# A change to a kernel

A Trainium2 kernel in Tile. Each change is traced through the code before it is run; then its result is given, and at the end why.

## The inputs

From the reference program:

~~~python
D_MODEL = 1024
BATCH = 1
SEQ = 256
DEPTH = 2
N_HEADS = 16
N_KV_HEADS = 4
HEAD_DIM = D_MODEL // N_HEADS
GROUP = N_HEADS // N_KV_HEADS
QKV_DIM = (N_HEADS + 2 * N_KV_HEADS) * HEAD_DIM
ROT_DIM = HEAD_DIM // 4
ROPE_THETA = 500000.0
MOBA_BLOCK = 256
MOBA_TOPK = 3
MOBA_QCHUNK = 16
SWA_WINDOW = 128
D_FF = 3584
N_EXPERTS = 8
TOP_K = 2
PLE_DIM = 256
LN_EPS = 1e-5
N_EVEN = (DEPTH + 1) // 2
N_ODD = DEPTH // 2
kernel_name = "moba_swa_sink_deepnorm_moe_hybrid"
_drawn_inputs = setup_inputs
def setup_inputs(seed: int = 0) -> dict:
    key = jax.random.key(seed)
    ks = jax.random.split(key, 20)
    f32 = jnp.float32
    beta = (8.0 * DEPTH) ** -0.25
    def nrm(k, shape, fan_in, scale=1.0):
        return jax.random.normal(k, shape, f32) * (scale * fan_in ** -0.5)
    x = jax.random.normal(ks[0], (BATCH, SEQ, D_MODEL), f32)
    p = jax.random.normal(ks[1], (DEPTH, BATCH, SEQ, PLE_DIM), f32)
    positions = jnp.broadcast_to(jnp.arange(SEQ, dtype=jnp.int32)[None, :], (BATCH, SEQ))
    w_qkv = nrm(ks[2], (DEPTH, D_MODEL, QKV_DIM), D_MODEL)
    w_o = nrm(ks[3], (DEPTH, N_HEADS * HEAD_DIM, D_MODEL), N_HEADS * HEAD_DIM, beta)
    ln_mix_g = 1.0 + 0.05 * jax.random.normal(ks[4], (DEPTH, D_MODEL), f32)
    ln_mix_b = 0.02 * jax.random.normal(ks[5], (DEPTH, D_MODEL), f32)
    ln_ffn_g = 1.0 + 0.05 * jax.random.normal(ks[6], (DEPTH, D_MODEL), f32)
    ln_ffn_b = 0.02 * jax.random.normal(ks[7], (DEPTH, D_MODEL), f32)
    sinks = 0.5 * jax.random.normal(ks[8], (N_ODD, N_HEADS), f32)
    w_ffn_gate = nrm(ks[9], (N_EVEN, D_MODEL, D_FF), D_MODEL)
    w_ffn_up = nrm(ks[10], (N_EVEN, D_MODEL, D_FF), D_MODEL)
    w_ffn_down = nrm(ks[11], (N_EVEN, D_FF, D_MODEL), D_FF, beta)
    w_router = nrm(ks[12], (N_ODD, D_MODEL, N_EXPERTS), D_MODEL)
    w_exp_gate = nrm(ks[13], (N_ODD, N_EXPERTS, D_MODEL, D_FF), D_MODEL)
    w_exp_up = nrm(ks[14], (N_ODD, N_EXPERTS, D_MODEL, D_FF), D_MODEL)
    w_exp_down = nrm(ks[15], (N_ODD, N_EXPERTS, D_FF, D_MODEL), D_FF, beta)
    w_ple_proj = nrm(ks[16], (DEPTH, PLE_DIM, D_MODEL), PLE_DIM, 0.5)
    w_ple_gate = nrm(ks[17], (DEPTH, D_MODEL, D_MODEL), D_MODEL)
    return {"x": x, "p": p, "positions": positions, "w_qkv": w_qkv, "w_o": w_o,
            "ln_mix_g": ln_mix_g, "ln_mix_b": ln_mix_b, "ln_ffn_g": ln_ffn_g, "ln_ffn_b": ln_ffn_b,
            "sinks": sinks, "w_ffn_gate": w_ffn_gate, "w_ffn_up": w_ffn_up, "w_ffn_down": w_ffn_down,
            "w_router": w_router, "w_exp_gate": w_exp_gate, "w_exp_up": w_exp_up, "w_exp_down": w_exp_down,
            "w_ple_proj": w_ple_proj, "w_ple_gate": w_ple_gate}
def setup_inputs(seed=0):
    import zlib
    import numpy as np
    out = dict(_drawn_inputs(seed))
    spreads = {}
    factors = {'sinks': 8.0}
    for name, (base, spread) in spreads.items():
        noise = np.random.default_rng([zlib.crc32(name.encode()), seed]).standard_normal(out[name].shape)
        drawn = base * np.exp(spread * noise) if base else spread * noise
        out[name] = __import__('jax').numpy.asarray(drawn.astype(out[name].dtype))
    for name, factor in factors.items():
        out[name] = (out[name] * factor).astype(out[name].dtype)
    return out
~~~

## The kernel

This version passes the check below. Parts that the changes do not touch are left out, as marked.

~~~python
import math
from contextlib import ExitStack, contextmanager
import numpy as np
import concourse.bass as bass
import concourse.tile as tile
from concourse import mybir
from concourse._compat import with_exitstack
from concourse.masks import make_identity
F32 = mybir.dt.float32
F32R = mybir.dt.float32r
BF16 = mybir.dt.bfloat16
I32 = mybir.dt.int32
U32 = mybir.dt.uint32
AF = mybir.ActivationFunctionType
ALU = mybir.AluOpType
AX = mybir.AxisListType
PSUM = bass.MemoryType.PSUM
P = 128
D = 1024
S = 256
NT = S // P
KD = D // P
NH, NKV, DH = 16, 4, 64
NQ = NH * DH
NK = NKV * DH
QKV = NQ + 2 * NK
ROT = DH // 4
HALF = ROT // 2
THETA = 500000.0
DFF = 3584
NE = 8
PLE = 256
DEPTH = 2
EPS = 1e-5
ALPHA = (2.0 * DEPTH) ** 0.25
NEG = -1e30
CB = 512
NFC = DFF // CB
C = 128
XHL = True
Z = True
EARLY = 3, 4
@with_exitstack
def trunk(ctx: ExitStack, tc: tile.TileContext, a: dict, out: bass.AP):
    nc = tc.nc
    const = ctx.enter_context(tc.tile_pool(name="const", bufs=1))
    act = ctx.enter_context(tc.tile_pool(name="act", bufs=1))
    wraw = ctx.enter_context(tc.tile_pool(name="wraw", bufs=1))
    whl = ctx.enter_context(tc.tile_pool(name="whl", bufs=1))
    ps = ctx.enter_context(tc.tile_pool(name="ps", bufs=1, space=PSUM))
    def acc_bank(name):
        return ps.tile([P, CB], F32, tag="acc", bufs=4, name=name)
    def gu_bank(name):
        return ps.tile([P, CB], F32, tag="gu", bufs=2, name=name)
    def tr_bank(name):
        return ps.tile([P, CB], F32, tag="tr", bufs=2, name=name)
    def dram(t, offset, ap):
        return bass.AP(tensor=t.tensor, offset=t.offset + offset, ap=ap)
    xring = ctx.enter_context(tc.tile_pool(name="xring", bufs=1))
    standing = [(wraw, "raw", 3)], [(whl, "", 4)]
    second = [(xring, "xraw", 2)], [(xring, "x", 1)]
    rings, used = {}, {}
    def use_rings(raw, hl):
        rings["raw"], rings["hl"] = raw, hl
        used["n"] = 0
        for kind in rings:
            for _, tag, size in rings[kind]:
                used[kind, tag] = list(range(used["n"] - 1000, used["n"] - 1000 + size))
                used["n"] += size
    def ring_slot(kind, tag=None):
        z = min((z for z in rings[kind] if tag in (None, z[1])), key=lambda z: used[kind, z[1]][0])
        used["n"] += 1
        used[kind, z[1]] = used[kind, z[1]][1:] + [used["n"]]
        return z
    use_rings(*standing)
    def w_load(src, row0, nk, width, col0, cols, name, parts=1):
        pool, tag, size = ring_slot("raw")
        raw = pool.tile([P, 2048], F32, tag=tag, bufs=size, name=f"raw_{name}")
        m = nk // parts
        for i in range(parts):
            nc.sync.dma_start(
                raw[:, i * m * cols:(i + 1) * m * cols].rearrange("p (k c) -> p k c", c=cols),
                dram(src, (row0 + i * m * P) * width + col0, [[width, P], [P * width, m], [1, cols]]),
            )
        return raw, nk, cols, name
    def w_parts(loaded, piece, tag=None):
        raw, nk, cols, name = loaded
        pool, tag, size = ring_slot("hl", tag)
        hi = pool.tile([P, 2048], F32R, tag=tag + "hi", bufs=size, name=f"hi_{name}")
        lo = pool.tile([P, 2048], F32R, tag=tag + "lo", bufs=size, name=f"lo_{name}")
        n = nk * cols
        pieces = [slice(i * piece, (i + 1) * piece) for i in range(n // piece)]
        def high(i):
            cs = pieces[i]
            nc.scalar.activation(hi[:, cs], raw[:, cs], AF.Copy)
        def low(i):
            cs = pieces[i]
            nc.vector.tensor_tensor(lo[:, cs], raw[:, cs], hi[:, cs].bitcast(F32), op=ALU.subtract)
        return (hi[:, :n].rearrange("p (k c) -> p k c", c=cols),
                lo[:, :n].rearrange("p (k c) -> p k c", c=cols)), high, low
    def w_split(loaded, piece=1024, tag=None):
        unit, high, low = w_parts(loaded, piece, tag)
        for i in range(loaded[1] * loaded[2] // piece):
            high(i)
            low(i)
        return unit
    def w_unit(*args, piece=1024):
        return w_split(w_load(*args), piece)
    def mm3(o, xh, xl, wh, wl, start, stop):
        nc.tensor.matmul(o, xh, wh, start=start, stop=False)
        nc.tensor.matmul(o, xh, wl, start=False, stop=False)
        nc.tensor.matmul(o, xl, wh, start=False, stop=stop)
    def split_psum(hi, lo, src):
        nc.scalar.activation(hi, src, AF.Copy)
        nc.vector.tensor_tensor(lo, src, hi.bitcast(F32), op=ALU.subtract)
    @contextmanager
    def in_order(engines=("PE", "DVE", "Activation", "Pool")):
        traced = nc.cur_bb.bb.instructions
        start = len(traced)
        yield
        for e in engines:
            last = None
            for ins in traced[start:]:
                if ins.engine == getattr(mybir.EngineType, e):
                    if last is not None:
                        tc.add_manual_dep(ins, last.name, mybir.DependencyInfo(
                            mybir.DependencyClass.NoSync, mybir.DependencyReason.DATA), reason="in_order")
                    last = ins
    x = []
    for t in range(NT):
        x.append(act.tile([P, D], F32, tag=f"x{t}", name=f"x_in{t}"))
    def x_load(t):
        nc.sync.dma_start(x[t], a["x"][0, t * P:(t + 1) * P, :])
    x_load(0)
    ident = const.tile([P, P], F32, name="ident")
    make_identity(nc, ident)
    identb = const.tile([P, P], BF16, name="identb")
    nc.vector.tensor_copy(identb, ident)
    m_own = const.tile([P, P], BF16, name="m_own")
# ... lines 140 to 143 left out
    for i in range(DEPTH):
        m = const.tile([P, 2, P], BF16, name=f"m_two{i}")
# ... lines 146 to 149 left out
        nc.gpsimd.affine_select(m[:, 1, :], m[:, 1, :], pattern=[[-1, P]],
                                compare_op=ALU.is_ge, fill=NEG, base=0, channel_multiplier=1)
        m_two.append(m)
    mhalf = const.tile([P, 1], F32, name="mhalf")
    nc.vector.memset(mhalf, -0.5)
    inv = (np.float32(1.0) / np.power(np.float32(THETA), np.arange(0, ROT, 2, dtype=np.float32) / np.float32(ROT))).astype(np.float32)
    invt = const.tile([P, NT, HALF], F32, name="invt")
    for j in range(HALF):
        nc.vector.memset(invt[:, :, j:j + 1], float(inv[j]))
    cosd = const.tile([P, NT, 2, HALF], F32, name="cosd")
    sinn = const.tile([P, NT, 2, HALF], F32, name="sinn")
    def rope_tables():
        posi = const.tile([P, NT], I32, name="posi")
        nc.sync.dma_start(posi, a["positions"].rearrange("b (t p) -> p (b t)", p=P))
        posf = const.tile([P, NT], F32, name="posf")
        nc.vector.tensor_copy(posf, posi)
        ang = const.tile([P, NT, HALF], F32, name="ang")
        nc.vector.tensor_tensor(ang, invt, posf[:, :, None].to_broadcast([P, NT, HALF]), op=ALU.mult)
        w = [const.tile([P, NT, HALF], F32, name=f"rw{i}") for i in range(4)]
# ... lines 169 to 171 left out
        def cut(v, bits):
            m, e = math.frexp(v)
            return math.ldexp(math.floor(m * 2.0 ** bits), e - bits)
# ... lines 175 to 195 left out
    def transposed(xt, t, name, bank=None):
        hi, lo = x_parts(t, name)
        for h in range(2):
            transpose_half(xt, hi, lo, h, (bank or tr_bank)(f"pt_{name}{t}{h}"))
        return hi, lo
    def x_parts(t, name):
        b = act.tile([P, 2, KD, P], F32R, tag=f"xT{t}", name=f"xT_{name}{t}")
        return b[:, 0], b[:, 1]
    def transpose_half(xt, hi, lo, h, pt):
        for k in range(4):
            nc.tensor.transpose(pt[:, k * P:(k + 1) * P], xt[:, (4 * h + k) * P:(4 * h + k + 1) * P], ident)
        v = pt.rearrange("p (k t) -> p k t", k=4)
        split_psum(hi[:, 4 * h:4 * h + 4, :], lo[:, 4 * h:4 * h + 4, :], v)
    def ln_params(g, b, i):
        ln = act.tile([P, 2, D], F32, tag="ln", name="ln")
        for m, v in enumerate((g, b)):
            nc.sync.dma_start(ln[:, m], dram(v, i * D, [[0, P], [1, D]]))
        return ln[:, 0], ln[:, 1]
    def ln_tiles(t):
        return (act.tile([P, 2, nc.vector.BN_STATS_DIM], F32, tag=f"st{t}", name="st"),
                act.tile([P, 4], F32, tag=f"mv{t}", name="mv"))
    def ln_stats(st, z, c):
        nc.vector.bn_stats(st[:, c, :], z[:, c * CB:(c + 1) * CB])
    def ln_scale(st, mv):
        nc.vector.bn_aggr(mv[:, 0:2], st.rearrange("p a b -> p (a b)"))
        nc.vector.tensor_scalar(mv[:, 2:3], mv[:, 1:2], EPS, None, op0=ALU.add)
        nc.gpsimd.tensor_tensor(mv[:, 3:4], mv[:, 2:3], mhalf, op=ALU.pow)
    def ln_center(z, xo, mv, lg, cs):
        nc.vector.scalar_tensor_tensor(xo[:, cs], z[:, cs], mv[:, 0:1], lg[:, cs], op0=ALU.subtract, op1=ALU.mult)
    def ln_shift(xo, mv, lb, cs):
        nc.vector.scalar_tensor_tensor(xo[:, cs], xo[:, cs], mv[:, 3:4], lb[:, cs], op0=ALU.mult, op1=ALU.add)
    halves = [slice(c * CB, (c + 1) * CB) for c in range(2)]
    def layer_norm(z, lg, lb, xo, t):
        st, mv = ln_tiles(t)
        for c in range(2):
            ln_stats(st, z, c)
        ln_scale(st, mv)
        for cs in halves:
            ln_center(z, xo, mv, lg, cs)
            ln_shift(xo, mv, lb, cs)
    def new_x(t, name):
        return act.tile([P, D], F32, tag=f"x{t}", name=f"{name}{t}")
    def ple_operands(i):
        pv = act.tile([P, NT, 2, P], F32, tag="z0", name=f"p{i}")
        w = act.tile([P, NT, 2, 2, P], F32R, tag="z1", name=f"pT{i}")
        nc.sync.dma_start(pv, a["p"][i, 0].rearrange("(t q) (k c) -> q t k c", t=NT, k=2))
        for t in range(NT):
            pt = tr_bank(f"plt{i}{t}")
            for k in range(2):
                nc.tensor.transpose(pt[:, k * P:(k + 1) * P], pv[:, t, k, :], ident)
            split_psum(w[:, t, 0], w[:, t, 1], pt[:, :2 * P].rearrange("p (k t) -> p k t", k=2))
        return [(w[:, t, 0], w[:, t, 1]) for t in range(NT)]
    def ple_proj(i, pT, unit):
        wh, wl = unit
        pj = {}
        for t in range(NT):
            for c in range(2):
                b = acc_bank(f"pj{i}{t}{c}")
                for k in range(2):
                    cs = slice(c * CB, (c + 1) * CB)
                    mm3(b, pT[t][0][:, k, :], pT[t][1][:, k, :], wh[:, k, cs], wl[:, k, cs], k == 0, k == 1)
                s = act.tile([P, CB], F32, tag=f"pj{t}{c}", name=f"pj{t}{c}")
# ... lines 258 to 260 left out
    def mixer(i, x, xT, rest=None):
        odd = i % 2 == 1
        with tc.tile_pool(name=f"mix{i}", bufs=1, reuse_waits="tile") as mp:
            wq, wo = a["w_qkv"], a["w_o"]
            kT = []
            for h in range(2):
                b = xring.tile([P, 2, 2, 2, S], F32R, tag="xraw", bufs=2, name=f"kT{h}")
                kT.append((b[:, 0], b[:, 1]))
            kzb = xring.tile([P, 2048], F32, tag="xhi", bufs=1, name="kz")
            rtmp = kzb[:, 1536:1792].rearrange("p (t h a d) -> p t h a d", t=NT, h=8, a=2)
            kzb = kzb[:, :1536].rearrange("p (t g d) -> p t g d", t=NT, g=NKV)
            kz = [kzb[:, t] for t in range(NT)]
            qTb = xring.tile([P, NT, 2, 4, P], F32R, tag="xlo", bufs=1, name="qT")
            v = mp.tile([P, NT, NK], F32, name="v")
            for t in range(NT):
                nc.gpsimd.memset(kz[t], 0.0)
            if odd:
                sk = mp.tile([P, NH], F32, name="sk")
                nc.sync.dma_start(sk, dram(a["sinks"], (i // 2) * NH, [[0, P], [1, NH]]))
            def q_units(j):
                src = dram(wq, i * D * QKV, [[1, 1]])
                return [w_unit(src, h * 4 * P, 4, QKV, j * CB, CB, f"qkv{i}{j}{h}", piece=512) for h in range(2)]
            def project(j, us, t):
                b = gu_bank(f"qkv{i}{j}{t}")
                for k in range(KD):
                    wh, wl = us[k // 4]
                    mm3(b, xT[t][0][:, k, :], xT[t][1][:, k, :], wh[:, k % 4, :], wl[:, k % 4, :],
                        k == 0, k == KD - 1)
                return b
            def rope(xv, nh, t, name):
                tmp = rtmp[:, t]
                r = xv[:, :, 0:ROT].rearrange("p h (a d) -> p h a d", a=2)
                for s in range(2):
                    nc.vector.tensor_tensor(
                        tmp[:, :nh, s, :], r[:, :, 1 - s, :],
                        sinn[:, t, None, s, :].to_broadcast([P, nh, HALF]), op=ALU.mult)
                for s in range(2):
                    nc.vector.tensor_tensor(
                        r[:, :, s, :], r[:, :, s, :],
                        cosd[:, t, None, s, :].to_broadcast([P, nh, HALF]), op=ALU.mult)
                nc.vector.tensor_tensor(r, r, tmp[:, :nh], op=ALU.add)
            def keys(t, kv):
                nc.vector.tensor_copy(kz[t][:, :, DH:2 * DH], kv[:, 0:NK].rearrange("p (g d) -> p g d", g=NKV))
                nc.scalar.activation(v[:, t, :], kv[:, NK:2 * NK], AF.Copy)
                rope(kz[t][:, :, DH:2 * DH], NKV, t, "k")
            def key_parts(h):
                kTh, kTl = kT[h]
                for t in range(NT):
                    pt = tr_bank(f"kt{i}{h}{t}")
                    for gg in range(2):
                        for b in range(2):
                            c0 = DH if b == 0 else 0
                            nc.tensor.transpose(pt[:, (2 * gg + b) * P:(2 * gg + b + 1) * P],
                                                kz[t][:, 2 * h + gg, c0:c0 + P], ident)
                    split_psum(kTh[:, :, :, t * P:(t + 1) * P], kTl[:, :, :, t * P:(t + 1) * P],
                               pt.rearrange("p (g b t) -> p g b t", g=2, b=2))
            aTs, qT, PT = {}, {}, {}
            def queries(h, t, bank):
                q = mp.tile([P, 8, DH], F32, tag="q", bufs=2, name="q")
                nc.scalar.activation(q.rearrange("p h d -> p (h d)"), bank, AF.Copy, scale=DH ** -0.5)
                rope(q, 8, t, "q")
                qTh, qTl = qTb[:, t, 0], qTb[:, t, 1]
                pt = tr_bank(f"qt{i}{h}{t}")
                for pr in range(4):
                    nc.tensor.transpose(pt[:, pr * P:(pr + 1) * P],
                                        q[:, 2 * pr:2 * pr + 2, :].rearrange("p h d -> p (h d)"), ident)
                split_psum(qTh, qTl, pt.rearrange("p (k t) -> p k t", k=4))
                qT[h, t] = qTh, qTl
            def scores(h, t, bank, pool):
# ... lines 330 to 346 left out
                sm = mp.tile([P, 3, 4], F32, tag="sm", bufs=4, name="sm")
                nm, su, rs = sm[:, 0, :hb], sm[:, 1, :hb], sm[:, 2, :hb]
                nc.vector.tensor_reduce(nm, s3, axis=AX.X, op=ALU.max, negate=True)
                if odd:
                    es = mp.tile([P, 4], F32, tag="es", bufs=4, name="es")
# ... lines 352 to 354 left out
                pm = mp.tile([P, CB], F32, tag="pm", bufs=2, name="pm")
# ... lines 356 to 367 left out
                w = mp.tile([P, 4, P], F32, tag="pT", bufs=4, name="pT")
                nc.scalar.copy(w.rearrange("p b t -> p (b t)"), pt)
                PT[h, t, bank] = w
            def values(h, t):
                hb = CB // ((t + 1) * P)
                if h == 0:
                    aTs[t] = [mp.tile([P, KD, P], F32R, name=f"aT{s}{t}") for s in "hl"]
# ... lines 375 to 386 left out
            def attend(h, t, pools):
                n = 2 * (t + 1)
                for bank in range(n):
                    scores(h, t, bank, pools[bank])
                values(h, t)
            warm = mp.tile([P, 1], F32, name="warm")
# ... lines 393 to 402 left out
            src = dram(wo, i * D * D, [[1, 1]])
            us = {(h, c): w_unit(src, h * 4 * P, 4, D, c * CB, CB, f"wo{i}{h}{c}")
                  for h in range(2) for c in range(2)}
            lg, lb = ln_params(a["ln_mix_g"], a["ln_mix_b"], i)
# ... lines 407 to 416 left out
            pj = ple_proj(i, pT, pp)
            attend(1, 0, [gu_bank] * 2)
            attend(1, 1, [gu_bank, gu_bank, acc_bank, acc_bank])
            xo, xT = [], []
            for t in range(NT):
                ob = [acc_bank(f"ob{i}{t}{c}") for c in range(2)]
                for h in range(2):
                    for c in range(2):
                        wh, wl = us[h, c]
                        for k in range(4):
                            mm3(ob[c], aTs[t][0][:, 4 * h + k, :], aTs[t][1][:, 4 * h + k, :],
                                wh[:, k, :], wl[:, k, :], h == 0 and k == 0, h == 1 and k == 3)
                z = residual(x, ob, t)
                xn = new_x(t, "xm")
                layer_norm(z, lg, lb, xn, t)
                xo.append(xn)
                xT.append(transposed(xn, t, f"b{i}"))
        return xo, xT, pj
    def buffers(fp):
        return {k: [fp.tile([P, CB], F32, name=f"{k}{n}") for n in range(2)] for k in ("sg", "h")}
    def gate_up(hb, wg, wu, off, f, toks, name, by_token=False, piece=1024):
        us = {}
        for m, w in (("g", wg), ("u", wu)):
            src = dram(w, off, [[1, 1]])
            us[m] = [w_unit(src, h * 4 * P, 4, DFF, f * CB, CB, f"{m}{name}{f}{h}", piece=piece) for h in range(2)]
        order = [(m, n) for m in "gu" for n in range(len(toks))]
        if by_token:
            order.sort(key=lambda v: v[1])
        sg, hs = {}, {}
        for m, n in order:
            xh, xl = toks[n]
            b = gu_bank(f"{m}{name}{f}{n}")
            for k in range(KD):
                wh, wl = us[m][k // 4]
                mm3(b, xh[:, k, :], xl[:, k, :], wh[:, k % 4, :], wl[:, k % 4, :], k == 0, k == KD - 1)
            if m == "g":
                sg[n] = hb["sg"][(f + n) % len(hb["sg"])]
                nc.scalar.activation(sg[n], b, AF.Silu)
            else:
                hs[n] = hb["h"][(f + n) % len(hb["h"])]
                nc.vector.tensor_tensor(hs[n], b, sg[n], op=ALU.mult)
        return hs
    def h_parts(fp, hv, name, bufs=2):
        pt = tr_bank(f"ht{name}")
        for j in range(4):
            nc.tensor.transpose(pt[:, j * P:(j + 1) * P], hv[:, j * P:(j + 1) * P], ident)
        return h_split(fp, pt, bufs)
    def h_split(fp, pt, bufs):
        hh = fp.tile([P, 4, P], F32R, tag="hTh", bufs=bufs, name="hTh")
        hl = fp.tile([P, 4, P], F32R, tag="hTl", bufs=bufs, name="hTl")
        split_psum(hh, hl, pt.rearrange("p (k t) -> p k t", k=4))
        return hh, hl
    def down_units(wd, off, f, name):
        src = dram(wd, off, [[1, 1]])
        return [w_unit(src, f * CB + h * 2 * P, 2, D, 0, D, f"d{name}{f}{h}") for h in range(2)]
    def down(ob, parts, us, f):
        for k in range(4):
            for c in range(2):
                down_step(ob, parts, us, f, k, c)
    def down_step(ob, parts, us, f, k, c, by_col=False):
        hh, hl = parts
        if by_col:
            wh, wl = (v[:, k, :] for v in us[c])
        else:
            wh, wl = (v[:, k % 2, halves[c]] for v in us[k // 2])
        mm3(ob[c], hh[:, k, :], hl[:, k, :], wh, wl, f == 0 and k == 0, f == NFC - 1 and k == 3)
    def residual(x, ob, t):
        z = act.tile([P, D], F32, tag=f"z{t}", name=f"z{t}")
        for c in range(2):
            cs = slice(c * CB, (c + 1) * CB)
            nc.vector.scalar_tensor_tensor(z[:, cs], x[t][:, cs], ALPHA, ob[c], op0=ALU.mult, op1=ALU.add)
        return z
    def dense_ffn(i, x, xT):
# ... lines 490 to 492 left out
        with tc.tile_pool(name=f"ffn{i}", bufs=1, reuse_waits="tile") as fp:
            use_rings(standing[0] + second[0], standing[1] + second[1] + [(fp, "y", 1)])
            hb = buffers(fp)
            ob = [[acc_bank(f"fo{i}{t}{c}") for c in range(2)] for t in range(NT)]
            prev = None
            for f in range(NFC):
                hs = gate_up(hb, a["w_ffn_gate"], a["w_ffn_up"], off, f, xT, f"f{i}", f in (0, NFC - 1))
                if prev is not None:
                    us = down_units(a["w_ffn_down"], off, f - 1, f"f{i}")
                    for t in range(NT):
                        down(ob[t], prev[t], us, f - 1)
                prev = [h_parts(fp, hs[t], f"{i}{f}{t}") for t in range(NT)]
            us = down_units(a["w_ffn_down"], off, NFC - 1, f"f{i}")
            xo = []
            for t in range(NT):
                down(ob[t], prev[t], us, NFC - 1)
                z = residual(x, ob[t], t)
                xn = new_x(t, "xf")
                layer_norm(z, lg, lb, xn, t)
                xo.append(xn)
            use_rings(*standing)
        return xo
    iota1 = const.tile([P, C], F32, name="iota1")
    nc.gpsimd.iota(iota1, pattern=[[1, C]], base=1, channel_multiplier=0, allow_small_or_imprecise_dtypes=True)
    iota8 = const.tile([P, NE], F32, name="iota8")
    nc.gpsimd.iota(iota8, pattern=[[1, NE]], base=0, channel_multiplier=0, allow_small_or_imprecise_dtypes=True)
    before = const.tile([P, P], BF16, name="before")
    nc.gpsimd.memset(before, 1.0)
    nc.gpsimd.affine_select(before, before, pattern=[[1, P]], compare_op=ALU.is_gt, fill=0.0,
                            base=0, channel_multiplier=-1)
    ones = const.tile([P, P], BF16, name="ones")
    nc.gpsimd.memset(ones, 1.0)
    def router_parts(j):
        wr = const.tile([P, KD, NE], F32, name="wr")
        nc.sync.dma_start(wr, a["w_router"][j].rearrange("(k p) e -> p k e", p=P))
        wrh = const.tile([P, KD, NE], F32R, name="wrh")
        wrl = const.tile([P, KD, NE], F32R, name="wrl")
        nc.scalar.activation(wrh, wr, AF.Copy)
        nc.vector.tensor_tensor(wrl, wr, wrh.bitcast(F32), op=ALU.subtract)
        return wrh, wrl
    def route(i, xT, rp, wrh, wrl):
        j = i // 2
        gates, pos1, selb = [], [], []
        pl = tr_bank("rl")
        for t in range(NT):
            for k in range(KD):
                o = pl[:NE, t * P:(t + 1) * P]
                nc.tensor.matmul(o, wrh[:, k, :], xT[t][0][:, k, :], start=k == 0 and t == 0, stop=False)
                nc.tensor.matmul(o, wrl[:, k, :], xT[t][0][:, k, :], start=False, stop=False)
            for k in range(KD):
                o = pl[:NE, t * P:(t + 1) * P]
                nc.tensor.matmul(o, wrh[:, k, :], xT[t][1][:, k, :], start=False, stop=k == KD - 1 and t == 1)
        lT = rp.tile([NE, NT * P], F32, name="lT")
        nc.vector.tensor_copy(lT, pl[:NE, :NT * P])
        pq = tr_bank("rt")
        for t in range(NT):
            nc.tensor.transpose(pq[:, t * P:t * P + NE], lT[:, t * P:(t + 1) * P], ident[:NE, :NE])
        for t in range(NT):
            lgt = rp.tile([P, NE], F32, name=f"lgt{t}")
            nc.vector.tensor_copy(lgt, pq[:, t * P:t * P + NE])
            mx = rp.tile([P, 8], F32, name=f"mx{t}")
            ix = rp.tile([P, 8], U32, name=f"ix{t}")
            nc.vector.max_with_indices(out_max=mx, out_indices=ix, in_=lgt)
            ixf = rp.tile([P, 2], F32, name=f"ixf{t}")
            nc.vector.tensor_copy(ixf, ix[:, 0:2])
            w = rp.tile([P, 4], F32, name=f"w{t}")
# ... lines 559 to 563 left out
            oh = rp.tile([P, 2, NE], F32, name=f"oh{t}")
            for s in range(2):
                nc.vector.tensor_scalar(oh[:, s, :], iota8, ixf[:, s:s + 1], None, op0=ALU.is_equal)
            sb = rp.tile([P, NE], BF16, name=f"sb{t}")
            nc.vector.tensor_tensor(sb, oh[:, 0, :], oh[:, 1, :], op=ALU.add)
            g = rp.tile([P, NE], F32, name=f"g{t}")
            nc.vector.tensor_scalar(g, oh[:, 0, :], w[:, 2:3], None, op0=ALU.mult)
            nc.vector.scalar_tensor_tensor(g, oh[:, 1, :], w[:, 3:4], g, op0=ALU.mult, op1=ALU.add)
            gates.append(g)
            selb.append(sb)
            pp = tr_bank(f"pp{t}")
            nc.tensor.matmul(pp[:, :NE], before, sb, start=True, stop=t == 0)
            if t == 1:
                nc.tensor.matmul(pp[:, :NE], ones, selb[0], start=False, stop=True)
            p1 = rp.tile([P, NE], F32, name=f"p1{t}")
            nc.vector.scalar_tensor_tensor(p1, pp[:, :NE], 1.0, sb, op0=ALU.add, op1=ALU.mult)
            pos1.append(p1)
        pc = tr_bank("cnt")
        for t in range(NT):
            nc.tensor.matmul(pc[:, :NE], ones, selb[t], start=t == 0, stop=t == NT - 1)
        most = rp.tile([P, 1], F32, name="most")
        nc.vector.tensor_reduce(most, pc[:, :NE], axis=AX.X, op=ALU.max)
        mosti = rp.tile([P, 1], I32, name="mosti")
        nc.vector.tensor_copy(mosti, most)
        return gates, pos1, mosti
    def moe(i, x, xT, router, pj):
        j = i // 2
        y = [act.tile([P, D], F32, tag=f"z{t}", name=f"y{t}") for t in range(NT)]
        with tc.tile_pool(name=f"route{i}", bufs=1, reuse_waits="tile") as rp:
            use_rings(standing[0] + second[0] + ([(rp, "zraw", 1)] if Z else []) + [(act, "ln", 1), (act, "xT1", 1)]
                      + ([] if XHL else [(xring, "xhi", 1), (xring, "xlo", 1)]), standing[1] + (second[1] if XHL else []))
            off = j * NE * D * DFF
            first = {m: [w_load(dram(w, off, [[1, 1]]), h * 4 * P, 4, DFF, 0, CB, f"{m}e00{h}") for h in range(2)]
                     for m, w in (("g", a["w_exp_gate"]), ("u", a["w_exp_up"]))}
            us0 = [w_split(v, 512) for v in first["g"]]
            first_u = [w_split(v, 512) for v in first["u"]]
            def first_gate(t):
                b = gu_bank(f"ge00{t}")
                gate_mm(b, xT[t], us0, range(KD))
                return b
            def h_buffers():
                b = act.tile([P, 2, CB], F32, tag="x0", name="sgh")
                return {"sg": [b[:, 0]], "h": [b[:, 1]]}
            early = []
            gb = [first_gate(0)]
            gates, pos1, most = route(i, xT, rp, *router)
            xs = []
            for t in range(NT):
                hi = rp.tile([P, D], F32R, name=f"xhi{t}")
                lo = rp.tile([P, D], F32R, name=f"xlo{t}")
                nc.scalar.activation(hi, x[t], AF.Copy)
                nc.vector.tensor_tensor(lo, x[t], hi.bitcast(F32), op=ALU.subtract)
                xs.append((hi, lo))
            gb.append(first_gate(1))
            for t in range(NT):
                nc.scalar.mul(y[t], x[t], ALPHA)
            hb = h_buffers()
            sg0 = act.tile([P, NT, CB], F32, tag="x1", name="sg0")
            for t in range(NT):
                nc.scalar.activation(sg0[:, t], gb[t], AF.Silu)
            def first_chunk(xe, pe):
                g = acc_bank("sgg")
                for t in range(NT):
                    nc.tensor.matmul(g, pe[t].bitcast(F32), sg0[:, t], start=t == 0, stop=t == NT - 1)
                nc.scalar.activation(hb["sg"][0], g, AF.Copy)
                b = gu_bank("ue00")
                gate_mm(b, xe, first_u, range(KD))
                nc.vector.tensor_tensor(hb["h"][0], b, hb["sg"][0], op=ALU.mult)
                return [hb["h"][0]]
            def slots(fp, e, p1):
                pe = []
                for t in range(NT):
                    q = fp.tile([P, C], F32R, tag=f"pe{t}", bufs=2, name=f"pe{t}")
                    nc.vector.tensor_scalar(q, iota1, p1[t][:, e:e + 1], None, op0=ALU.is_equal)
                    pe.append(q)
                return pe
            def slots_T(fp, e, pe):
                pt = tr_bank(f"ppt{e}")
                for t in range(NT):
                    nc.tensor.transpose(pt[:, t * P:(t + 1) * P], pe[t].bitcast(F32), ident)
                peT = fp.tile([P, NT, P], F32R, tag="peT", bufs=2, name="peT")
                nc.scalar.activation(peT.rearrange("p a b -> p (a b)"), pt[:, :NT * P], AF.Copy)
                return peT
            def gather(e, pe, s, b):
                g = b[s]
                for h in range(2):
                    pg = tr_bank(f"pg{e}{s}{h}")
                    for k in range(4):
                        ks = slice((4 * h + k) * P, (4 * h + k + 1) * P)
                        for t in range(NT):
                            nc.tensor.matmul(pg[:, k * C:(k + 1) * C], xs[t][s][:, ks], pe[t],
                                             start=t == 0, stop=t == NT - 1)
                    dst = g[:, 4 * h:4 * h + 4, :].rearrange("p k t -> p (k t)")
                    if s == 0:
                        nc.scalar.activation(dst, pg, AF.Copy)
                    else:
                        nc.vector.tensor_copy(dst, pg)
            def scatter_parts(fp, ob, c):
                o = act.tile([P, 2, CB], F32R, tag="x1", name="o")
                split_psum(o[:, 0], o[:, 1], ob[c])
                return o[:, 0], o[:, 1]
            def scatter_mm(sp, peT, parts, t):
                for n, o in enumerate(parts):
                    nc.tensor.matmul(sp, peT[:, t, :], o, start=n == 0, stop=n == 1)
            def scatter_add(sp, e, peT, parts, c, t):
                scatter_mm(sp, peT, parts, t)
                scatter_sum(sp, e, c, t)
            def scatter_sum(sp, e, c, t):
                nc.vector.scalar_tensor_tensor(y[t][:, halves[c]], sp, gates[t][:, e:e + 1], y[t][:, halves[c]],
                                               op0=ALU.mult, op1=ALU.add)
            def scatter(fp, e, ob, peT):
                for c in range(2):
                    parts = scatter_parts(fp, ob, c)
                    for t in range(NT):
                        scatter_add(tr_bank(f"sp{e}{c}{t}"), e, peT, parts, c, t)
            def experts(fp, p1, name, first=None):
                pe, peT = slots(fp, 0, p1), {}
                xe = x_parts(0, "e0")
                for s in range(2):
                    gather(0, pe, s, xe)
                peT[0] = slots_T(fp, 0, pe)
                prev = pend = None
                def finish(prev):
                    pe, pf, parts, ob = prev
                    us = down_units(a["w_exp_down"], (j * NE + pe) * D * DFF, pf, f"{name}{pe}")
                    down(ob, parts, us, pf)
                    return (pe, ob) if pf == NFC - 1 else None
                for e in range(NE):
                    off = (j * NE + e) * D * DFF
                    ob = [acc_bank(f"eo{name}{e}{c}") for c in range(2)]
                    for f in range(NFC):
                        if f == 0 and prev is not None:
                            pend = finish(prev)
                            prev = None
                        if first is not None and e == 0 and f == 0:
                            hs = first(xe, pe)
                        else:
                            hs = gate_up(hb, a["w_exp_gate"], a["w_exp_up"], off, f, [xe], f"{name}{e}")
                        if pend is not None:
                            scatter(fp, pend[0], pend[1], peT[pend[0]])
                            pend = None
                        if prev is not None:
                            pend = finish(prev)
                        if first is not None and e == NE - 1:
                            for m, at in enumerate(EARLY):
                                if f == at:
                                    if XHL:
                                        rings["hl"] = standing[1]
                                    else:
                                        rings["raw"] = [z for z in rings["raw"] if z[1] not in ("xhi", "xlo")]
                                    early.append(w_load(*ple_gate_blocks(i)[m]))
                                    rings["hl"] = standing[1] + second[1]
                                    used.setdefault(("hl", "x"), [0])
                                    early[m] = w_split(early[m], tag="x" if m == 0 else "")
                                    rings["hl"] = standing[1]
                        parts = h_parts(fp, hs[0], f"{name}{e}{f}", 1)
                        prev = (e, f, parts, ob)
                        if e + 1 < NE:
                            if f == 2:
                                pe = slots(fp, e + 1, p1)
                                peT[e + 1] = slots_T(fp, e + 1, pe)
                            if f == NFC - 1:
                                xe = x_parts(0, f"e{e + 1}")
                                for s in range(2):
                                    gather(e + 1, pe, s, xe)
                if first is not None:
                    return prev[2], prev[3], peT[NE - 1]
                pend = finish(prev)
                scatter(fp, pend[0], pend[1], peT[pend[0]])
            def last_down(b, parts, unit):
                for n, (m, w) in enumerate(((0, 0), (1, 0), (0, 1))):
                    for k in range(4):
                        nc.tensor.matmul(b, parts[m][:, k, :], unit[w][:, k, :], start=False, stop=n == 2 and k == 3)
            def ending(parts, ob, peT, oparts, sig):
                e, f = NE - 1, NFC - 1
                src = dram(a["w_exp_down"], (j * NE + e) * D * DFF, [[1, 1]])
                blocks = [(src, f * CB, 4, D, c * CB, CB, f"dl{c}") for c in range(2)]
                rings["raw"] = [z for z in rings["raw"] if z[1] not in ("ln", "xT1")]
                raws = [w_load(*b, parts=n) for b, n in zip(blocks, (1, 2))]
                lg, lb = ln_params(a["ln_ffn_g"], a["ln_ffn_b"], i)
                late = [w_load(*b) for b in ple_gate_blocks(i)[len(early):]]
                (st0, mv0), (st1, mv1) = (ln_tiles(t) for t in range(NT))
                xh = [x_parts(t, f"c{i}") for t in range(NT)]
                sp = [[tr_bank(f"sl0{c}") for c in range(2)], [gu_bank(f"sl1{c}") for c in range(2)]]
                with in_order():
                    ws = [w_split(raws[0], tag="")]
                    last_down(ob[0], parts, ws[0])
                    ws.append(w_split(raws[1], tag=""))
                    pg = [w_parts(r, CB, "") for r in late]
                    units = early + [p[0] for p in pg]
                    todo = [(m, n) for m in range(len(pg)) for n in range(4)]
                    def high(count):
                        for m, n in todo[:count]:
                            pg[m][1](n)
                        highs.extend(todo[:count])
                        del todo[:count]
                    def low(count):
                        for m, n in highs[:count]:
                            pg[m][2](n)
                        del highs[:count]
                    highs = []
                    o0 = oparts(ob, 0)
                    last_down(ob[1], parts, ws[1])
                    scatter_mm(sp[0][0], peT, o0, 0)
                    scatter_mm(sp[1][0], peT, o0, 1)
                    o1 = oparts(ob, 1)
                    scatter_sum(sp[0][0], e, 0, 0)
                    ln_stats(st0, y[0], 0)
                    scatter_add(sp[0][1], e, peT, o1, 1, 0)
                    scatter_mm(sp[1][1], peT, o1, 1)
                    high(8)
                    ln_stats(st0, y[0], 1)
                    ln_scale(st0, mv0)
                    xo = [new_x(t, "xf") for t in range(NT)]
                    for cs in halves:
                        ln_center(y[0], xo[0], mv0, lg, cs)
                        ln_shift(xo[0], mv0, lb, cs)
                    for h in range(2):
                        scatter_sum(sp[1][h], e, h, 1)
                        transpose_half(xo[0], *xh[0], h, tr_bank(f"c0{h}"))
                    for h in range(2):
                        ln_stats(st1, y[1], h)
                    high(8)
                    low(4)
                    ln_scale(st1, mv1)
                    b = [acc_bank(f"pl{c}") for c in range(2)]
                    gate_step(b[0], xh[0], units, 0, "hh hl lh".split(), True)
                    gate_step(b[0], xh[0], units, 1, "hh hl lh".split(), False, True)
                    s0 = gate_sigmoid(b[0], sig(0, 0))
                    gate_step(b[1], xh[0], units[2:], 0, "hh lh hl".split(), True)
                    for cs in halves:
                        ln_center(y[1], xo[1], mv1, lg, cs)
                        ln_shift(xo[1], mv1, lb, cs)
                    low(4)
                    for h in range(2):
                        transpose_half(xo[1], *xh[1], h, gu_bank(f"c1{h}"))
                    gate_step(b[1], xh[0], units[2:], 1, "hh lh hl".split(), False, True)
                    s1 = gate_sigmoid(b[1], sig(0, 1))
                    gate_out(xo, 0, halves[0], s0, pj[0, 0], True)
                    gate_out(xo, 0, halves[1], s1, pj[0, 1], True)
                    ple_token(xo, 1, xh[1], pj, units, sig, True)
                return lg, lb
            def finish(lg, lb, sig):
                us = [w_unit(*b) for b in ple_gate_blocks(i)]
                xo = [new_x(t, "xf") for t in range(NT)]
                for t in range(NT):
                    layer_norm(y[t], lg, lb, xo[t], t)
                for t in range(NT):
                    ple_token(xo, t, transposed(xo[t], t, f"c{i}"), pj, us, sig, True)
            with tc.tile_pool(name=f"moe{i}", bufs=1, reuse_waits="tile") as fp:
                def sig(t, c):
                    return fp.tile([P, CB], F32, tag=("hTh", "hTl")[c], bufs=1, name="sig")
                parts, ob, peT = experts(fp, pos1, "e", first_chunk)
                lns = ending(parts, ob, peT, lambda *v: scatter_parts(fp, *v), sig)
                with tc.If(nc.values_load(most[0:1, 0:1], min_val=0, max_val=S) > C):
                    use_rings(standing[0] + second[0], standing[1] + second[1])
                    hb = h_buffers()
                    pos2 = []
                    for t in range(NT):
                        q = fp.tile([P, NE], F32, name=f"pos2{t}")
                        nc.vector.tensor_scalar(q, pos1[t], float(C), None, op0=ALU.subtract)
                        pos2.append(q)
                    experts(fp, pos2, "m")
                    finish(*lns, sig)
            use_rings(*standing)
    def ple_gate_blocks(i):
        src = dram(a["w_ple_gate"], i * D * D, [[1, 1]])
        return [(src, h * 4 * P, 4, D, c * CB, CB, f"pg{i}{c}{h}") for c in range(2) for h in range(2)]
    def gate_mm(b, xT, units, ks):
        xh, xl = xT
        for u in range(2):
            steps = [k for k in ks if k // 4 == u]
            wh, wl = units[u]
            for k in steps:
                nc.tensor.matmul(b, xh[:, k, :], wh[:, k % 4, :], start=k == 0, stop=False)
                nc.tensor.matmul(b, xh[:, k, :], wl[:, k % 4, :], start=False, stop=False)
            for k in steps:
                nc.tensor.matmul(b, xl[:, k, :], wh[:, k % 4, :], start=False, stop=k == KD - 1)
    def gate_step(b, xT, units, u, kinds, first=False, last=False):
        for n, kind in enumerate(kinds):
            x, w = xT["hl".index(kind[0])], units[u]["hl".index(kind[1])]
            for k in range(4):
                nc.tensor.matmul(b, x[:, 4 * u + k, :], w[:, k, :], start=first and n == k == 0,
                                 stop=last and n == len(kinds) - 1 and k == 3)
    def gate_sigmoid(b, s):
        nc.scalar.activation(s, b, AF.Sigmoid)
        return s
    def gate_out(x, t, cs, s, pj, emit):
        nc.vector.tensor_tensor(s, s, pj, op=ALU.mult)
        nc.vector.tensor_tensor(x[t][:, cs], s, x[t][:, cs], op=ALU.add)
        if emit:
            nc.sync.dma_start(out[0, t * P:(t + 1) * P, cs], x[t][:, cs])
    def ple_token(x, t, xT, pj, us, sig, emit):
        for c in range(2):
            s = sig(t, c)
            parts = 2 if emit and (t, c) == (NT - 1, 1) else 1
            n = CB // parts
            for m in range(parts):
                b = acc_bank(f"pg{t}{c}{m}")[:, :n]
                cs = slice(m * n, (m + 1) * n)
                gate_mm(b, xT, [[w[:, :, cs] for w in u] for u in us[2 * c:2 * c + 2]], range(KD))
                gate_sigmoid(b, s[:, cs])
                gate_out(x, t, slice(c * CB + m * n, c * CB + (m + 1) * n), s[:, cs], pj[t, c][:, cs], emit)
    xT = [transposed(x[0], 0, "a")]
    def rest():
        x_load(1)
        xT.append(transposed(x[1], 1, "a"))
        rope_tables()
    for i in range(DEPTH):
        last = i == DEPTH - 1
        if i % 2:
            router = router_parts(i // 2)
        x, xT, pj = mixer(i, x, xT, None if i else rest)
        if last:
            moe(i, x, xT, router, pj)
        else:
# ... lines 880 to 882 left out
            for t in range(NT):
                ple_token(x, t, xT[t], pj, us, lambda t, c: act.tile([P, CB], F32, tag=f"z{t}", name="sig"), False)
            xT = [transposed(x[t], t, f"d{i}") for t in range(NT)]
_INS = ["x", "p", "positions", "w_qkv", "w_o", "ln_mix_g", "ln_mix_b", "ln_ffn_g", "ln_ffn_b", "sinks",
        "w_ffn_gate", "w_ffn_up", "w_ffn_down", "w_router", "w_exp_gate", "w_exp_up", "w_exp_down",
        "w_ple_proj", "w_ple_gate"]
def kernel(**inputs):
# ... lines 890 to 893 left out
    for name in _INS:
        v = np.ascontiguousarray(inputs[name])
        arrays[f"in_{name}_dram"] = v
        aps[name] = nc.dram_tensor(f"in_{name}_dram", v.shape, mybir.dt.from_np(v.dtype), kind="ExternalInput").ap()
    out = nc.dram_tensor("out_0_dram", (1, S, D), F32, kind="ExternalOutput").ap()
# ... lines 899 to 903 left out
~~~

## The check

Each version is built for the chip and then run in the instruction-level simulator with its race detector on. The run must end, and the outputs must be finite and agree with the reference within bounds. A version can fail by a data race, a semaphore race, a deadlock, NaN or inf, wrong values, a read of memory that it has not written, or a refusal by the build. The simulator fills memory that was never written with NaN and refuses most reads of bytes that still belong to an earlier tile. Tile gives a tile its slot at its first write; tiles of one tag take their slots in the order in which the code first writes them, while other ready work may be reordered; a deadlock over slots is found when the kernel is built.

## Change 1, to the kernel above

~~~diff
--- before.py
+++ after.py
@@ -39,6 +39,7 @@
 C = 128
 XHL = True
 Z = True
+SL = 2
 EARLY = 3, 4
 @with_exitstack
 def trunk(ctx: ExitStack, tc: tile.TileContext, a: dict, out: bass.AP):
@@ -716,6 +717,8 @@
                                     used.setdefault(("hl", "x"), [0])
                                     early[m] = w_split(early[m], tag="x" if m == 0 else "")
                                     rings["hl"] = standing[1]
+                        if first is not None and e == NE - 1 and f == NFC - 1:
+                            return hs[0], ob, peT[e]
                         parts = h_parts(fp, hs[0], f"{name}{e}{f}", 1)
                         prev = (e, f, parts, ob)
                         if e + 1 < NE:
@@ -726,15 +729,13 @@
                                 xe = x_parts(0, f"e{e + 1}")
                                 for s in range(2):
                                     gather(e + 1, pe, s, xe)
-                if first is not None:
-                    return prev[2], prev[3], peT[NE - 1]
                 pend = finish(prev)
                 scatter(fp, pend[0], pend[1], peT[pend[0]])
             def last_down(b, parts, unit):
                 for n, (m, w) in enumerate(((0, 0), (1, 0), (0, 1))):
                     for k in range(4):
                         nc.tensor.matmul(b, parts[m][:, k, :], unit[w][:, k, :], start=False, stop=n == 2 and k == 3)
-            def ending(parts, ob, peT, oparts, sig):
+            def ending(fp, h, ob, peT, oparts, sig):
                 e, f = NE - 1, NFC - 1
                 src = dram(a["w_exp_down"], (j * NE + e) * D * DFF, [[1, 1]])
                 blocks = [(src, f * CB, 4, D, c * CB, CB, f"dl{c}") for c in range(2)]
@@ -744,8 +745,11 @@
                 late = [w_load(*b) for b in ple_gate_blocks(i)[len(early):]]
                 (st0, mv0), (st1, mv1) = (ln_tiles(t) for t in range(NT))
                 xh = [x_parts(t, f"c{i}") for t in range(NT)]
-                sp = [[tr_bank(f"sl0{c}") for c in range(2)], [gu_bank(f"sl1{c}") for c in range(2)]]
+                sp = [[tr_bank(f"sl0{c}") for c in range(2)], [gu_bank(f"sl1{c}") for c in range(1 if SL == 2 else 2)]]
+                if SL == 2:
+                    sp[1].append(None)
                 with in_order():
+                    parts = h_parts(fp, h, f"e{e}{f}", 1)
                     ws = [w_split(raws[0], tag="")]
                     last_down(ob[0], parts, ws[0])
                     ws.append(w_split(raws[1], tag=""))
@@ -765,11 +769,17 @@
                     o0 = oparts(ob, 0)
                     last_down(ob[1], parts, ws[1])
                     scatter_mm(sp[0][0], peT, o0, 0)
-                    scatter_mm(sp[1][0], peT, o0, 1)
+                    if not SL:
+                        scatter_mm(sp[1][0], peT, o0, 1)
+                    scatter_sum(sp[0][0], e, 0, 0)
                     o1 = oparts(ob, 1)
-                    scatter_sum(sp[0][0], e, 0, 0)
                     ln_stats(st0, y[0], 0)
-                    scatter_add(sp[0][1], e, peT, o1, 1, 0)
+                    scatter_mm(sp[0][1], peT, o1, 0)
+                    if SL:
+                        scatter_mm(sp[1][0], peT, o0, 1)
+                    scatter_sum(sp[0][1], e, 1, 0)
+                    if SL == 2:
+                        sp[1][1] = tr_bank("sl11")
                     scatter_mm(sp[1][1], peT, o1, 1)
                     high(8)
                     ln_stats(st0, y[0], 1)
@@ -780,7 +790,7 @@
                         ln_shift(xo[0], mv0, lb, cs)
                     for h in range(2):
                         scatter_sum(sp[1][h], e, h, 1)
-                        transpose_half(xo[0], *xh[0], h, tr_bank(f"c0{h}"))
+                        transpose_half(xo[0], *xh[0], h, (gu_bank if SL == 2 and h == 0 else tr_bank)(f"c0{h}"))
                     for h in range(2):
                         ln_stats(st1, y[1], h)
                     high(8)
@@ -813,8 +823,8 @@
             with tc.tile_pool(name=f"moe{i}", bufs=1, reuse_waits="tile") as fp:
                 def sig(t, c):
                     return fp.tile([P, CB], F32, tag=("hTh", "hTl")[c], bufs=1, name="sig")
-                parts, ob, peT = experts(fp, pos1, "e", first_chunk)
-                lns = ending(parts, ob, peT, lambda *v: scatter_parts(fp, *v), sig)
+                h, ob, peT = experts(fp, pos1, "e", first_chunk)
+                lns = ending(fp, h, ob, peT, lambda *v: scatter_parts(fp, *v), sig)
                 with tc.If(nc.values_load(most[0:1, 0:1], min_val=0, max_val=S) > C):
                     use_rings(standing[0] + second[0], standing[1] + second[1])
                     hb = h_buffers()
~~~

### Trace

1. The hunks in order.
   - `SL = 2` is a new module constant.
   - In `experts`, at `e == NE - 1 and f == NFC - 1` with `first` set, the function returns `hs[0], ob, peT[e]` before `h_parts`. The old return of `prev[2], prev[3], peT[NE - 1]` is removed.
   - `ending` takes `fp, h` in place of `parts`.
   - `sp[1]` gets one gu bank, then `None`. `h_parts` now runs inside `in_order()` (tags `tr`, `hTh`, `hTl`).
   - The scatter block is reordered: `scatter_sum(sp[0][0])` comes earlier, the `sp[1][0]` matmuls move after the `sp[0][1]` matmuls, and `sp[1][1]` becomes `tr_bank("sl11")`.
   - The first `transpose_half` of token 0 uses a gu bank.
   - The call site passes `h` through.

2. The early return, last expert (e=7, f=6, since NFC = 3584/512 = 7). Is the down step of f=5 lost? Before the return, `if prev is not None: pend = finish(prev)` runs with `prev = (7, 5, parts, ob)`, so its 24 matmuls on `ob` are traced. `finish` returns None because 5 is not NFC-1. The EARLY loads sit at f=3 and f=4, before the return. The skipped code after it, `prev = ...` and the `e + 1 < NE` branch, would do nothing useful at e=7. In the second call, `experts(fp, pos2, "m")`, `first` is None, so neither return is taken and `finish(prev)` runs as before. `peT[e]` with e=7 equals `peT[NE - 1]`, written at e=6, f=2. Nothing is lost here.

3. Does `h` still hold its data when `ending` reads it? It is `hb["h"][0]`, half of a tile of act tag `x0`. The next tile of that tag is `xo[0] = new_x(0, "xf")`, first written by `ln_center(y[0], xo[0], ...)`, far after the transposes in `h_parts`. Between the return and `h_parts` only loads and tile() calls are traced. The read comes before the next owner, so this closes.

4. The tags of `h_parts(fp, h, ..., 1)`: `hTh` and `hTl` with one slot each. The previous holders are the f=5 parts, read by `down`, which is traced earlier. The later holders in `ending` are the `sig` tiles, first written after `last_down`. Order by first write is f=5 parts, these parts, `sig`; each release precedes the next need.

5. PSUM tag `tr`, two slots. `sl00` and `sl01` are made by tile() before `h_parts`, but a slot is given at first write. First-write order is `hte76`, `sl00`, `sl01`, `sl11`, `c01`. `hte76` takes slot A and is released after `split_psum`. `sl00` takes B. `sl01` takes A, available once the split has read it. `sl11` needs B, released after `scatter_sum(sp[0][0], e, 0, 0)`, which is now traced earlier. `c01` needs A, released after `scatter_sum(sp[0][1], e, 1, 0)`, traced earlier too. Banks close in the written order.

6. PSUM tag `gu`, two slots. The holders are the last gate and up banks of f=6, then `sl10`, `c00`, `c10`, `c11`. The gate bank is read by Silu and the up bank by the multiply, both before. `c10` needs the slot of `sl10`, read by `scatter_sum(sp[1][0], e, 0, 1)`, which stands before the token 1 transposes. `sp[1][1]` is no longer None when `scatter_mm(sp[1][1], peT, o1, 1)` runs, because `sp[1][1] = tr_bank("sl11")` is the line above. Closed.

7. The SBUF tiles of the scatter operands. `oparts` is `lambda *v: scatter_parts(fp, *v)`, and that function holds `o = act.tile([P, 2, CB], F32R, tag="x1", name="o")`. The pool is `act = ... tile_pool(name="act", bufs=1)` and the call gives no `bufs`, so tag `x1` has a single slot. `o0` and `o1` are two tiles of that one slot. `o1` is first written by the `nc.scalar.activation(hi, src, AF.Copy)` of its `split_psum`, and that write must wait until every reader of `o0` has run.

8. The readers of `o0`. Before the change they were `scatter_mm(sp[0][0], peT, o0, 0)` and `scatter_mm(sp[1][0], peT, o0, 1)`, both traced before `o1 = oparts(ob, 1)`. After the change, with SL = 2, `if not SL` is false, so only the first stands before `o1`. The second is under `if SL:` and follows `scatter_mm(sp[0][1], peT, o1, 0)`.
   - The PE order becomes: M1 `scatter_mm(sp[0][0], o0)`, M2 `scatter_mm(sp[0][1], o1)`, M3 `scatter_mm(sp[1][0], o0)`, M4 `scatter_mm(sp[1][1], o1)`.

9. Can the scheduler put M3 before M2 and so free the slot? M3 needs only `o0`, `peT` and the gu bank, all ready. But all four are inside `with in_order():`, whose default engines include "PE". For each PE instruction it calls `tc.add_manual_dep(ins, last.name, ...)` on the previous PE instruction in traced order. So M3 cannot be placed before M2. The pool-less SyncE is irrelevant here, and no block exit falls between the two.

10. The cycle, followed through. The Activation copy that first writes `o1` waits for the slot `x1`. The slot is released only after M3, the last reader of `o0`. M3 is chained behind M2. M2 reads `o1` through `o[:, 0]` and `o[:, 1]`, so it waits for that copy and for the DVE subtract. Copy → M3 → M2 → copy: nothing can start. Is there a second slot elsewhere? `standing`, `second` and the extra rings name `ln`, `xT1`, `zraw`, `xraw`, `x`, never `x1`, so none adds one. The other tenants of `x1`, `sg0` and `xo[1]`, only compete for it.

11. Remaining places, briefly. `scatter_sum(sp[0][0], e, 0, 0)` before `o1` reads only PSUM, gates and `y[0]`; its operands are legal on VectorE, with one tensor input in PSUM. The `c00` bank in gu is a full 2 KiB bank of the same shape as the tr bank, so `transpose_half` fits. `finish(*lns, sig)` still receives `lg, lb`. None of these would fail.

12. Weighing. The slots and bank orders close except for act tag `x1`, where one slot must serve two tiles whose lifetimes overlap by the PE order that `in_order` fixes. This holds on every schedule and does not depend on the omitted lines. Tile's slot allocation meets it when the kernel is built, before any value could go wrong or an earlier tile's bytes be read. The forecast is a deadlock over the slot of `o`.

Verdict before the run: it deadlocks (chance of passing: 4 in 100).

### Result

The version deadlocked.

~~~text
DeadlockException: Deadlock detected!
Tile o_12104 (needed by I-12105, InstActivation from kernel.py::115) is waiting for a slot of tag 'x1' of pool 'act' (bufs=1); all of that tag's slots are held by o_12086.
If the tiles on a line above must be live at the same time, raise bufs= for their tag or give some of them another tag.
  line 909, in kernel: with tile.TileContext(nc) as tc:
~~~

## Trying a fix

Steps 7 to 10 found this fault: `o_12086` is `o0`, holding the one slot of `x1` (bufs=1), and I-12105 is the Activation copy that first writes `o_12104`, which is `o1`. The repair keeps the new matmul order and gives `o1` the slot of tag `x0`.

~~~diff
--- before.py
+++ after.py
@@ -660,6 +660,6 @@
                     else:
                         nc.vector.tensor_copy(dst, pg)
-            def scatter_parts(fp, ob, c):
-                o = act.tile([P, 2, CB], F32R, tag="x1", name="o")
+            def scatter_parts(fp, ob, c, tag="x1"):
+                o = act.tile([P, 2, CB], F32R, tag=tag, name="o")
                 split_psum(o[:, 0], o[:, 1], ob[c])
                 return o[:, 0], o[:, 1]
@@ -773,5 +773,5 @@
                         scatter_mm(sp[1][0], peT, o0, 1)
                     scatter_sum(sp[0][0], e, 0, 0)
-                    o1 = oparts(ob, 1)
+                    o1 = oparts(ob, 1, "x0")
                     ln_stats(st0, y[0], 0)
                     scatter_mm(sp[0][1], peT, o1, 0)
~~~

`o0` and `o1` no longer compete. Tag `x0` goes from `sgh`, last read by the transposes of `h_parts`, to `o1`, then to `xo[0]`, whose first write stands after both matmul groups on `o1`. The tile fills the same 4 KiB per partition, so no space is added. The expert loop keeps `x1` through the default. The remaining risk is a second fault among the moved PSUM banks or the left-out lines, which looks small. Chance of passing: 90 in 100.

The patched version passed the check.

The run confirms that a separate slot for `o1` ends the deadlock, with the `SL = 2` banks and the new matmul order kept; it was not run on a chip. The patch cures the fault for the check. It gives up one overlap: the first `ln_center` into `xo[0]`, also of tag `x0`, now waits for `scatter_mm(sp[1][1], peT, o1, 1)` too. For the other group that reads `o1` it already waited, through `y[0]` and its statistics. The other use of `scatter_parts`, in `scatter`, needs no mending.

## Why change 1 failed

A tile of a one-slot tag can be first written only when every access of the tile before it has run, which is how Tile releases tiles. `in_order()` fixes the order of those readers on the PE in the code. Before the change both `scatter_mm` calls on `o0` were traced before `o1 = oparts(ob, 1)`, so no reader of `o0` stood behind a reader of `o1`.

On a chip. The build stops while the instructions are being ordered, so no program exists and nothing reaches a chip.

The trace in hindsight. Steps 7 to 10 decided it: one `x1` slot, the late reader of `o0`, and the PE chain that fixes its place. Recounted: step 2's 24 matmuls (4 × 2 × 3), the last chunk f=6, and the first-write orders of the `tr` and `gu` banks hold. At least three lists are incomplete, and the cycle depends on none of the gaps. In step 10, "The other tenants of `x1`, `sg0` and `xo[1]`" leaves out `x_in1`, `xm1`, the dense layer's `xf1`, the `o` tiles of the other experts and the tenants in the `tc.If` block; its list of ring tags leaves out `raw`, the empty tag and `y`. In step 8, the readers of `o0` leave out the subtract of `split_psum`, which reads `o[:, 0]` and stands before the matmuls. The first result settles that no second slot exists, but does not test the closures of steps 3 to 6, since the build stopped. The patched version does: it passed with the early return, the moved `h_parts` and the `SL = 2` banks. In it the next tile of tag `x0` after `h` is `o1`, no longer `xo[0]` as in step 3. No deciding step rested on left-out lines.

To carry over. When an access of a single-slot tile is moved after the first write of the next tile of that tag, list every access of the old tile and check that none must wait, for example through an enforced engine order or through data, for the new tile to be written.
